# A change to a kernel

A Trainium2 kernel in raw Bass. Each change is traced through the code before it is run; then its result is given, and at the end why.

## The inputs

From the reference program:

~~~python
D_MODEL = 1024
BATCH = 1
SEQ = 256
DEPTH = 2
N_MIXERS = 2
N_SSM_LAYERS = (DEPTH + 1) // 2
N_ATTN_LAYERS = DEPTH // 2
SSM_WIDTH = D_MODEL
SSM_GROUP = 16
SSM_GROUPS = SSM_WIDTH // SSM_GROUP
SSM_STATE = 64
DT_MIN = 1e-3
DT_MAX = 1e-1
HEAD_DIM = 128
N_HEADS = D_MODEL // HEAD_DIM
ATTN_WIDTH = N_HEADS * HEAD_DIM
ROT_DIM = HEAD_DIM // 4
ROPE_THETA = 500000.0
MOBA_BLOCK = 256
MOBA_TOPK = 3
Q_CHUNK = 128
NORM_EPS = 1e-6
MLA_HEADS = 8
MLA_NOPE = 64
MLA_ROPE = 32
MLA_V = 64
MLA_Q_RANK = 256
MLA_KV_RANK = 128
Q_BLOCK = 128
CONV_CH = 512
CONV_WIDTH = 31
RET_HEADS = 4
RET_DK = 128
RET_DV = 256
RET_CHUNK = 128
FFN_HIDDEN = -(-8 * D_MODEL // (3 * 256)) * 256
N_BRANCH = 3
ROPE_BASE = 10000.0
EPS = 1e-6
IN_SPLITS = (MLA_Q_RANK, MLA_KV_RANK, MLA_ROPE, 2 * CONV_CH,
             RET_HEADS * RET_DK, RET_HEADS * RET_DK, RET_HEADS * RET_DV, RET_HEADS * RET_DV,
             N_BRANCH * D_MODEL)
_drawn_inputs = setup_inputs
def setup_inputs(seed=0):
    out = dict(first_inputs(seed))
    for name, value in second_inputs(seed + 1).items():
        if name != "x":
            out[name + "_2"] = value
    return out
def setup_inputs(seed=0):
    import zlib
    import numpy as np
    out = dict(_drawn_inputs(seed))
    spreads = {}
    factors = {'norm_g': 3.538,
     'ssm_a_re': 43.493,
     'ssm_b_glu': 8.0,
     'attn_q_gain': 8.0,
     'attn_k_gain': 8.0,
     'ln_ffn_post_2': 16.783,
     'mla_q_norm_2': 21.819,
     'mla_kv_norm_2': 8.0,
     'conv_ln_g_2': 22.512,
     'conv_ln_b_2': 23.856,
     'ret_gn_g_2': 27.552,
     'ln_mix_post_2': 8.0,
     'ln_ffn_pre_2': 3.658,
     'conv_b_dw_2': 8.0,
     'ret_decay_logits_2': 29.72}
    for name, (base, spread) in spreads.items():
        noise = np.random.default_rng([zlib.crc32(name.encode()), seed]).standard_normal(out[name].shape)
        drawn = base * np.exp(spread * noise) if base else spread * noise
        out[name] = __import__('jax').numpy.asarray(drawn.astype(out[name].dtype))
    for name, factor in factors.items():
        out[name] = (out[name] * factor).astype(out[name].dtype)
    return out
~~~

## The kernel

This version passes the check below. Parts that the changes do not touch are left out, as marked.

~~~python
import math
from contextlib import ExitStack
import numpy as np
import concourse.bass as bass
from concourse import mybir
F32 = mybir.dt.float32
F32R = mybir.dt.float32r
I32 = mybir.dt.int32
ALU = mybir.AluOpType
ACT = mybir.ActivationFunctionType
AX = mybir.AxisListType.X
P = 128
SEQ = 256
TT = SEQ // P
D = 1024
DT = D // P
EPS = 1e-6
GROUPS, GROUP, STATE = 64, 16, 64
SUB = 8
NSUB = SEQ // SUB
Q = GROUPS // 2
PARTS = 4
PQ = Q // PARTS
PCOLS = D // PARTS
JB = P // NSUB
GB = GROUPS // PARTS // JB
HEADS, HD = 8, 128
ROT = HD // 4
DEPTH2 = 2
MLA_H, NOPE, ROPE, MV = 8, 64, 32, 64
MQK = NOPE + ROPE
QR, KVR = 256, 128
CONV, TAPS = 512, 31
PAD = TAPS // 2
RH, RDK, RDV = 4, 128, 256
HID = 2816
HT = HID // P
# ... lines 38 to 98 left out
    base = np.float32(10000.0)
# ... lines 100 to 114 left out
def build(nc, stream, consts, x_in, ssm_ab, ssm_ldt, ssm_bc, rows, qk_gain, positions, decay, conv_p, lat_gain, out):
# ... lines 116 to 120 left out
    with ctx:
        def sb(name, shape, dt=F32, scope=None):
            return (scope or ctx).enter_context(nc.sbuf_tensor(name, shape, dt))
        def sem(name):
            return ctx.enter_context(nc.semaphore(name))
# ... lines 126 to 130 left out
        xT = sb("x_T", [P, TT, D])
        hT = sb("h_T", [P, TT, D])
# ... lines 133 to 138 left out
        lg = sb("log_gamma", [P, 16])
        lgw = sb("log_gamma_work", [P, 6, 16])
# ... lines 141 to 143 left out
        posi = sb("positions_i", [P, TT], I32)
# ... lines 145 to 147 left out
            ab = sb("ssm_ab", [P, 2, Q], F32, s1)
# ... lines 149 to 152 left out
            bc = sb("ssm_bc", [P, 4, GROUP, Q], F32, s1)
# ... lines 154 to 178 left out
            sq = sb("squares", [P, TT, 512], F32, s2)
# ... lines 180 to 190 left out
        with ExitStack() as s4:
# ... lines 192 to 205 left out
            with ExitStack() as s5:
# ... lines 207 to 215 left out
                m_st = sb("m_stat", [P, 2, 8], F32, s5)
# ... lines 217 to 224 left out
        consts_in, x_ld, ssm_in = sem("consts_in"), sem("x_in"), sem("ssm_in")
# ... lines 226 to 231 left out
        turned_lo = sem("turned_lo_made")
        mixed = sem("mixed_ready")
        dt_exp = sem("dt_exp")
        norm_sums = sem("norm_sums")
        norm_roots = sem("norm_roots")
        rows_normed = sem("rows_normed")
        ssm_rates = sem("ssm_rates")
        ssm_mag = sem("ssm_mag")
        decay_abs = sem("decay_abs")
        decay_exp = sem("decay_exp")
# ... lines 242 to 248 left out
        toeplitz_zero = sem("toeplitz_zero")
# ... lines 250 to 263 left out
        gelu_made = sem("gelu_made")
# ... lines 265 to 267 left out
        glu_rows = sem("glu_rows")
        x_updated = sem("x_updated")
# ... lines 270 to 276 left out
        attn_rows = sem("attn_rows")
# ... lines 278 to 316 left out
        ret_rows = sem("ret_rows")
        gate_tanh = sem("gate_tanh")
        mla_weighed = sem("mla_weighed")
# ... lines 320 to 327 stand in the diff
        ffn_tanh = sem("ffn_tanh")
        ffn_rows = sem("ffn_rows")
        decay_in = sem("decay_in")
        ssm_mats_in = sem("ssm_mats_in")
# ... lines 332 to 338 left out
        dve_steps = sem("dve_steps")
        pool_steps = sem("pool_steps")
        u_stored = [sem(f"u_stored{i}") for i in range(2)]
        mix_at, turn_at = {}, {}
# ... lines 343 to 348 left out
        def split_name(name):
            layer = int(name[1]) if name[0] == "L" else 0
            kind = name.split(".", 1)[1] if name[0] == "L" else name
            base = kind.rstrip("0123456789")
            return layer, base, int(kind[len(base):])
        def reader_of(name, t):
            l, kind, i = split_name(name)
            n = 2 * i + t + 1
            return {
# ... lines 358 to 363 left out
                "uq.": (mla_q_copied, 4 * l + n), "ukv.": (mla_v_copied, 4 * l + n),
                "ret.": ((ret_rope_read, 4 * l + n) if i < 2 else (ret_v_copied, 4 * l + n - 4) if i < 4
                         else (ret_g_silu, 4 * l + n - 8)),
# ... lines 367 to 381 stand in the diff
            n = gain_no[name]
            eng.wait_ge(gain_in[n % 2], 16 * (n // 2 + 1))
            return gains[:, n % 2, :]
# ... lines 385 to 399 left out
        def _(pe):
# ... lines 401 to 413 left out
            def run(n):
                nonlocal pos
                for _ in range(n):
                    s = slots[pos]
                    c = table[s["chunk"]]
                    par, w = c["index"] % 2, s["width"]
                    hi, lo, k0 = f_tiles(s["chunk"])
                    first, last = pos == c["first"], pos == c["first"] + c["n"] - 1
                    pe.wait_ge(lo_made, pos + 1)
                    for t in range(TT):
                        if first and acc_user[par]:
                            who, value = reader_of(acc_user[par], t)
                            pe.wait_ge(who, value)
                        for kk in range(s["nk"]):
                            k = k0 + s["k"] + kk
                            wh = w_hi[:, pos % R, kk * w:(kk + 1) * w]
                            wl = w_lo[:, pos % R, kk * w:(kk + 1) * w]
                            xh, xl = (f[:, k, t * P:(t + 1) * P] for f in (hi, lo))
                            o = acc[par][t][:, 0:w]
                            pe.matmul(o, xh, wh, start=first and kk == 0, stop=False)
                            pe.matmul(o, xl, wh, start=False, stop=False)
                            i = pe.matmul(o, xh, wl, start=False, stop=last and kk == s["nk"] - 1)
                    i.then_inc(slot_used, 1)
                    acc_user[par] = s["chunk"]
                    pos += 1
            def mix(name, who, value):
                n = len(mix_at)
                mix_at[name] = (n, pos)
                if mix_user[n % 2]:
# ... lines 443 to 449 stand in the diff
                    if n >= 2:
                        pe.wait_ge(turned_lo, n - 1)
                    for t in range(TT):
                        who, value = ready(t)
                        pe.wait_ge(who, value)
# ... lines 455 to 468 stand in the diff
                    b = mix(f"ssm{qd}.taps{e}", taps_copied, 2 * qd + e + 1)
                    rowsel = slice(64 * e, 64 * e + 64)
                    for q in range(PQ):
                        o = b[:, q * GROUP:(q + 1) * GROUP]
                        pe.matmul(o, bm[rowsel, 0, q, :], bc[rowsel, 2, :, PQ * qd + q], start=True, stop=False)
# ... lines 474 to 482 left out
            for qd in range(PARTS):
# ... lines 484 to 511 left out
                for e in range(2):
# ... lines 513 to 519 left out
                                              stop=(c == 1), skip_group_check=True)
# ... lines 521 to 539 stand in the diff
                    h, done = i - 1, base + i
                    if i < n_heads:
                        b = mix(f"{tag}.qk{i}", qk_copied, done + 1)
                        for n, src in enumerate((src_q, src_k)):
# ... lines 544 to 563 left out
                    if i > 0:
# ... lines 565 to 567 left out
                        for qt in range(TT):
                            for kt in range(TT):
                                x = pe.matmul(b[:, qt * dv:(qt + 1) * dv], probs_t[:, h % 2, qt, kt, :],
                                              src_v(kt, h), start=(kt == 0), stop=(kt == TT - 1))
                        x.then_inc(mixed, 1)
# ... lines 573 to 586 stand in the diff
                pe.wait_ge(conv_glu_rows, TT * (l + 1))
# ... lines 588 to 594 left out
                pe.wait_ge(mla_roped, 2 * TT * (l + 1))
# ... lines 596 to 602 stand in the diff
                    for n, src in enumerate((rqT, rkT)):
                        for t in range(TT):
                            x = pe.transpose(b[:, (2 * n + t) * P:(2 * n + t + 1) * P], src[:, t, h * RDK:(h + 1) * RDK], ident)
# ... lines 606 to 635 left out
                for n in range(2):
# ... lines 637 to 640 left out
                            x = pe.transpose(b[:, kk * SEQ + t * P:kk * SEQ + (t + 1) * P], gt[:, t, k * P:(k + 1) * P], ident)
# ... lines 642 to 667 stand in the diff
                if s >= R:
                    sp.wait_ge(lo_made, s - R + 1)
                src = stream[d["off"]:d["off"] + P * n].rearrange("(p n) -> p n", p=P)
                sp.dma_start(raw[:, s % R, 0:n], src).then_inc(raw_in[s % R], 16)
            sp.wait_ge(x_normed, 4 * DEPTH2)
            sp.dma_start(out, xT[:, :, :]).then_inc(out_stored, 16)
            sp.wait_ge(out_stored, 16)
        @block.scalar
        def _(act):
# ... lines 677 to 689 left out
            def run(n):
                nonlocal pos
                for name, end in chunks_ending(pos, pos + n):
                    splits(end + R - 1)
                    evac(name)
                pos += n
            def turn_hi(name, dst, ktiles, scale=1.0, k0=0):
                for k in range(0, ktiles, 2):
# ... lines 698 to 701 left out
                    act.activation(dst[:, k0 + k:k0 + k + nk, :], tp[n % 2][:, 0:nk * SEQ].rearrange("p (k t) -> p k t", t=SEQ),
                                   ACT.Copy, scale=scale).then_inc(turned_hi, 1)
            last_squares = None
            def squares(src, total, done, value):
                nonlocal last_squares
                if last_squares:
# ... lines 708 to 716 stand in the diff
                cols = slice(i * 512, (i + 1) * 512)
# ... lines 718 to 727 left out
                for t, b in enumerate(banks_of(act, name)):
                    read, value = who[t][0], who[t][1]
# ... lines 730 to 760 left out
                    elif kind == "ret." and i < 4:
                        act.activation(rv[:, t, odd], b, ACT.Copy).then_inc(read, 1)
                    elif kind == "ret.":
                        act.activation(rg[:, t, odd], b, ACT.Tanh, scale=0.5).then_inc(ret_g_tanh, 1)
                    elif kind == "gate.":
# ... lines 766 to 788 stand in the diff
            splits(R - 1)
            turn_hi("hn", f_hi, DT)
# ... lines 791 to 827 left out
            for qd in range(PARTS):
# ... lines 829 to 838 left out
                if qd + 1 < PARTS:
                    taps_and_turned_b(qd + 1)
            gelu_tanh(PARTS - 1)
            turn_hi("y", f_hi, DT, 0.5)
# ... lines 843 to 856 stand in the diff
                    if i < n_heads:
                        b = take(f"{tag}.qk{i}")
                        act.activation(qk[0:dk, i % 2, :], b[0:dk, :], ACT.Copy).then_inc(qk_copied, 1)
                    gap()
                    if i > 0:
                        b = take(f"{tag}.pt{i - 1}")
                        act.activation(probs_t[:, (i - 1) % 2, :, :, :].rearrange("p a b c -> p (a b c)"), b[:, :],
                                       ACT.Copy).then_inc(probs_T_copied, 1)
                    if i < n_heads:
                        b = take(f"{tag}.s{i}")
                        act.wait_ge(max_found, base + i + 1)
                        for t in range(TT):
                            src, col, scale = ((a_s[:, i % 2, t, :], t, 1.0) if masked else
                                               (b[:, t * SEQ:(t + 1) * SEQ], 6 + t, MQK ** -0.5))
# ... lines 871 to 884 stand in the diff
                run(12)
                act.wait_ge(pads_zero, l + 1)
                for n in range(2):
# ... lines 888 to 894 stand in the diff
                for h in range(RH):
                    act.wait_ge(decay_args, RH * l + h + 1)
                    act.activation(r_d[:, h, :, :], r_d[:, h, :, :], ACT.Exp).then_inc(decays_made, 1)
# ... lines 898 to 904 left out
                for n in range(2):
                    b = take(f"L{l}.cn{n}")
                    for kk in range(2):
                        k = 2 * n + kk
                        act.activation(cacc[:, k, :], b[:, kk * SEQ:(kk + 1) * SEQ], ACT.Identity,
                                       scale=cfp[:, k, TAPS + 1:TAPS + 2], bias=cfp[:, k, TAPS + 2:TAPS + 3]).then_inc(conv_affine, 1)
                act.wait_ge(conv_affine, 4 * l + 4)
                flat = cacc[:, :, :].rearrange("p k t -> p (k t)")
                act.activation(junk[:, :], flat, ACT.Tanh, scale=0.5).then_inc(conv_out_tanh, 1)
                act.wait_ge(conv_silu, l + 1)
                act.activation(f_hi[:, 4:8, :].rearrange("p k t -> p (k t)"), flat, ACT.Copy, scale=0.5).then_inc(conv_hi, 1)
                run(4)
                turn_hi(f"L{l}.ro", f_hi, DT, 0.5)
# ... lines 918 to 925 stand in the diff
                        run(4)
# ... lines 927 to 930 left out
        def _(dve):
# ... lines 932 to 946 left out
            def run(n):
                nonlocal pos
                for name, end in chunks_ending(pos, pos + n):
                    splits(end + R - 1)
                    evac(name)
                pos += n
# ... lines 953 to 962 left out
            def stt(o, a, s, b, op0=ALU.mult, op1=ALU.mult):
                return dve.scalar_tensor_tensor(out=o, in0=a, scalar=s, in1=b, op0=op0, op1=op1)
            def tt(o, a, b, op):
                return dve.tensor_tensor(o, a, b, op)
            def ts(o, a, s1_, s2_, op0, op1=None):
                return dve.tensor_scalar(o, a, s1_, s2_, op0, op1) if op1 else dve.tensor_scalar(o, a, s1_, s2_, op0)
            def cmul(o_r, o_i, a_r, a_i, b_r, b_i, w):
# ... lines 970 to 974 left out
                tt(o_r, w[0], w[1], ALU.subtract).then_inc(dve_steps, count())
# ... lines 976 to 985 stand in the diff
                cols = slice(i * 512, (i + 1) * 512)
# ... lines 987 to 993 left out
                    return
# ... lines 995 to 1001 stand in the diff
                for t, b in enumerate(banks_of(dve, name)):
                    read = who[t][0]
                    if kind == "ssm_in.":
                        dve.wait_ge(z_tanh, 2 * (i - 2) + t + 1)
                        stt(zT[:, t, odd], zT[:, t, odd], 1.0, b, ALU.add).then_inc(read, 1)
# ... lines 1007 to 1026 left out
                    elif kind in ("conv_o.", "ret_o."):
                        n = 1 if kind == "conv_o." else 2
                        stt(gat[:, n, t, cols], gat[:, n, t, cols], 1.0, b, ALU.add).then_inc(read, 1)
                        dve.wait_ge(read, who[t][1])
                        x = tt(gat[:, 0, t, cols], gat[:, 0, t, cols], gat[:, n, t, cols], ALU.add)
                        if n == 2:
# ... lines 1033 to 1038 stand in the diff
                        stt(ft[:, i % 2, t, :], ft[:, i % 2, t, :], 1.0, b[:, 0:FCH], ALU.add).then_inc(dve_steps, count())
                        dve.wait_ge(dve_steps, count.n)
                        tt(fh[:, i % 2, t, :], ft[:, i % 2, t, :], b[:, FCH:2 * FCH], ALU.mult).then_inc(read, 1)
                if kind == "glu." and name[0] != "L":
                    for t in range(TT):
                        dve.wait_ge(glu_tanh, 2 * i + t + 1)
                        stt(yT[:, t, cols], junk[:, 512 * t:512 * (t + 1)], 1.0, yT[:, t, cols], ALU.add).then_inc(glu_rows_half, 1)
# ... lines 1046 to 1052 stand in the diff
            dve.wait_ge(consts_in, 16)
            dve.wait_ge(ssm_in, 64)
# ... lines 1055 to 1069 left out
            for w, quarter in ((sin_w, 0.0), (cos_w, 0.25)):
# ... lines 1071 to 1080 left out
                if quarter:
                    ts(w, w, math.pi / 2, None, ALU.add).then_inc(dve_steps, count())
                    dve.wait_ge(dve_steps, count.n)
                last = ts(w, w, PI_IN, -PI_IN, ALU.min, ALU.max)
# ... lines 1085 to 1115 stand in the diff
            dve.tensor_copy(rcs[:, :, :, :].rearrange("p a t n -> p a (t n)"), both[:, :, Q:Q + RDK]).then_inc(dve_steps, count())
# ... lines 1117 to 1124 left out
            for k in range(3):
                src = (c_, sn_) if k == 0 else (par[:, 14, :], par[:, 15, :])
# ... lines 1127 to 1225 left out
            def gelu(qd):
                dve.wait_ge(y_in, 16 * TT * (qd + 1))
                g = gain_row(dve, "d_skip")
                cols = slice(qd * PCOLS, (qd + 1) * PCOLS)
# ... lines 1230 to 1258 left out
            def qk_norm_rope(i):
# ... lines 1260 to 1285 left out
                dve.wait_ge(dve_steps, count.n)
# ... lines 1287 to 1296 stand in the diff
                    gap()
                    if i < n_heads:
                        b = take(f"{tag}.s{i}")
                        sc = b[:, :].rearrange("p (t k) -> p t k", t=TT)
                        m = stt_[:, i % 2, :]
                        if masked:
                            src = a_s[:, i % 2, :, :]
                            mask = cst[:, C_MASK:C_MASK + TT * SEQ].rearrange("p (t k) -> p t k", t=TT)
                            stt(src, sc, HD ** -0.5, mask, ALU.mult, ALU.add).then_inc(scores_masked, 1)
                            dve.wait_ge(scores_masked, base + i + 1)
                            dve.tensor_reduce(m[:, 0:2], src, AX, ALU.max, negate=True).then_inc(max_found, 1)
                        else:
                            dve.tensor_reduce(m[:, 0:2], sc, AX, ALU.max, negate=True).then_inc(dve_steps, count())
                            dve.wait_ge(dve_steps, count.n)
                            ts(m[:, 6:8], m[:, 0:2], MQK ** -0.5, None, ALU.mult).then_inc(max_found, 1)
                    extra(i)
                    gap()
                    if i > 0:
                        h = i - 1
                        dve.wait_ge(probs_made, 2 * (base + h + 1))
                        m = stt_[:, h % 2, :]
                        dve.reciprocal(m[:, 4:6], m[:, 2:4]).then_inc(dve_steps, count())
                        b = take(f"{tag}.o{h}")
                        dve.wait_ge(dve_steps, count.n)
                        for t in range(TT):
                            ts(out_of(t, h), b[:, t * dv:(t + 1) * dv], m[:, 4 + t:5 + t], None, ALU.mult).then_inc(outs_scaled, 1)
            dve.wait_ge(x_updated, 4)
# ... lines 1324 to 1330 stand in the diff
                tt(hT[:, t, :], hT[:, t, :], szT[:, t, :], ALU.mult).then_inc(attn_rows, 1)
            turn_lo("attn_o", f_hi, f_lo, DT, 0.5)
# ... lines 1333 to 1369 left out
            def ret_rope(l, i, t, b, read):
# ... lines 1371 to 1380 left out
                tt(w[3], v[:, :, 0:half], s, ALU.mult).then_inc(read, 1)
# ... lines 1382 to 1397 stand in the diff
                    dve.wait_ge(x_normed, 4 * l)
# ... lines 1399 to 1419 left out
                def extra(i):
                    a, b = TAPS * i // 9, TAPS * (i + 1) // 9
                    mid = (a + b) // 2
# ... lines 1423 to 1429 stand in the diff
                    o = r_d[:, h, :, :].rearrange("p t k -> p (t k)")
                    c = 8 * l + h
                    ts(o, d_f, lg[:, c:c + 1], None, ALU.mult).then_inc(dve_steps, count())
                    dve.wait_ge(dve_steps, count.n)
                    stt(o, d_b, lg[:, c + RH:c + RH + 1], o, ALU.mult, ALU.add).then_inc(decay_args, 1)
# ... lines 1435 to 1490 left out
                stt(f_lo[:, 4:8, :].rearrange("p k t -> p (k t)"), flat, 0.5,
                    f_hi[:, 4:8, :].rearrange("p k t -> p (k t)").bitcast(F32), ALU.mult, ALU.subtract).then_inc(conv_split, 1)
                run(4)
                turn_lo(f"L{l}.ro", f_hi, f_lo, DT, 0.5)
# ... lines 1495 to 1501 stand in the diff
                for c in range(HT // 2 + 1):
                    if c < HT // 2:
                        run(4)
# ... lines 1505 to 1511 stand in the diff
            def tt(o, a, b, op):
                return pool.tensor_tensor(o, a, b, op)
            def load_gain(n):
                if n >= 2:
                    pool.wait_ge(GAINS[n - 2][1], GAINS[n - 2][2])
                pool.dma_start(gains[:, n % 2, :], rows[n, :].partition_broadcast(P)).then_inc(gain_in[n % 2], 16)
            def roots(o, sums, size, done):
                width = o.shape[1]
                pool.tensor_scalar(o, sums, 1.0 / size, EPS, ALU.mult, ALU.add).then_inc(pool_steps, count())
# ... lines 1521 to 1539 stand in the diff
            pool.memset(turn[:, 1, :, 0:1], 0.0).then_inc(pool_steps, count())
            pool.tensor_copy(v[:, 0:2, :], u8).then_inc(pool_steps, count())
            pool.tensor_copy(rho[:, :, :], par[:, 12, :].unsqueeze(2).broadcast_to([P, Q, NSUB])).then_inc(pool_steps, count())
            pool.wait_ge(pool_steps, count.n)
            pool.memset(rho[:, :, 0:1], 0.0).then_inc(pool_steps, count())
# ... lines 1545 to 1599 left out
            for qd in range(PARTS):
# ... lines 1601 to 1603 left out
                for t in range(TT):
                    cols = slice(qd * PCOLS, (qd + 1) * PCOLS)
# ... lines 1606 to 1619 left out
            for l in range(DEPTH2):
# ... lines 1621 to 1640 left out
                roots(r[:, 16:24], r[:, 0:16].rearrange("p (n m) -> p m n", m=2)[:, 1], 1.0, ret_roots)
                load_gain(7 + 5 * l)
# ... lines 1643 to 1653 stand in the diff
                        if l + 1 < DEPTH2:
                            load_gain(9 + 5 * l)
                if l + 1 < DEPTH2:
                    load_gain(10 + 5 * l)
def lay_out(inputs):
    a = {k: np.asarray(v) for k, v in inputs.items()}
    table, slots, total = weight_plan()
    def weights(name):
        l, kind = (int(name[1]), name.split(".", 1)[1]) if name[0] == "L" else (0, name)
        base = kind.rstrip("0123456789")
# ... lines 1664 to 1731 left out
~~~

## The check

Each version is built for the chip and then run in the instruction-level simulator with its race detector on. The run must end, and the outputs must be finite and agree with the reference within bounds. A version can fail by a data race, a semaphore race, a deadlock, NaN or inf, wrong values, a read of memory that it has not written, or a refusal by the build. The simulator fills memory that was never written with NaN and refuses most reads of bytes that still belong to an earlier tile. The race detector takes semaphore waits and drains, with what follows from them, as order. Queue order serves between TensorE's matmuls and transposes, except in the row-tile case below; on another engine it does not order a compute instruction's write after an earlier compute instruction's read, whatever the distance. It also counts as data races, when nothing orders them, two engines on one PSUM bank and 32-partition quadrant, reads included; two matmuls from different row tiles of one tiling mode into one bank and quadrant; and two Pool instructions in which different Q7 cores both read or both write the same 16 partitions, the cores being counted from each operand's start partition. A wait on an engine's compute instruction covers its earlier compute instructions. Most reads of SBUF or PSUM bytes last written under another tensor's name are refused, padding included.

## Change 1, to the kernel above

~~~diff
--- before.py
+++ after.py
@@ -320,8 +320,8 @@
         conv_weighed = sem("conv_weighed")
         ret_weighed = sem("ret_weighed")
         merged = sem("merged")
-        mix_copied = sem("mix_copied")
-        ffn_copied = sem("ffn_copied")
+        mix_scaled = sem("mix_scaled")
+        ffn_scaled = sem("ffn_scaled")
         post_sums = sem("post_sums")
         post_roots = sem("post_roots")
         x_normed = sem("x_normed")
@@ -367,15 +367,15 @@
                 "gate.": (gate_tanh, 12 * l + n),
                 "mla_o.": (mla_weighed, 4 * l + n), "conv_o.": (conv_weighed, 4 * l + n),
                 "ret_o.": (ret_weighed, 4 * l + n),
-                "out.": (mix_copied, 4 * l + n), "down.": (ffn_copied, 4 * l + n),
+                "out.": (mix_scaled, 4 * l + n), "down.": (ffn_scaled, 4 * l + n),
                 "ffn.": (ffn_rows, HT * l + n),
             }[kind]
         GAINS = [("norm0", rows_normed, 2), ("d_skip", gelu_made, 4), ("b_glu", glu_biased, 4),
                  ("norm1", rows_normed, 4)]
         for l in range(DEPTH2):
             GAINS += [(f"L{l}.mix_pre", rows_normed, 6 + 4 * l), (f"L{l}.gn", ret_rows, 2 * l + 2),
-                      (f"L{l}.mix_post", x_normed, 4 * l + 2), (f"L{l}.ffn_pre", rows_normed, 8 + 4 * l),
-                      (f"L{l}.ffn_post", x_normed, 4 * l + 4)]
+                      (f"L{l}.mix_post", mix_scaled, 4 * l + 4), (f"L{l}.ffn_pre", rows_normed, 8 + 4 * l),
+                      (f"L{l}.ffn_post", ffn_scaled, 4 * l + 4)]
         gain_no = {g[0]: n for n, g in enumerate(GAINS)}
         gain_in = [sem(f"gain_in{i}") for i in range(2)]
         def gain_row(eng, name):
@@ -443,7 +443,7 @@
                     pe.wait_ge(mix_user[n % 2][0], mix_user[n % 2][1])
                 mix_user[n % 2] = (who, value)
                 return mx[n % 2]
-            def turn(name, ktiles, src, ready):
+            def turn(name, ktiles, src, ready, feeds=False):
                 for k in range(0, ktiles, 2):
                     n = len(turn_at)
                     turn_at[f"{name}.{k // 2}"] = (n, pos)
@@ -455,14 +455,19 @@
                         for kk in range(min(2, ktiles - k)):
                             i = pe.transpose(tp[n % 2][:, kk * SEQ + t * P:kk * SEQ + (t + 1) * P], src(t, k + kk), ident)
                     i.then_inc(turned, 1)
+                    if feeds and k >= 4:
+                        run(1)
+                if feeds:
+                    for back in range(min(2, ktiles // 2) - 1, -1, -1):
+                        pe.wait_ge(turned_lo, len(turn_at) - back)
+                        run(1)
             def split_made():
                 pe.wait_ge(turned_lo, len(turn_at))
             def tiles_of(tensor):
                 return lambda t, k: tensor[:, t, k * P:(k + 1) * P]
             pe.wait_ge(consts_in, 16)
-            turn("hn", DT, tiles_of(hT), lambda t: (rows_normed, t + 1))
-            split_made()
-            run(8)
+            turn("hn", DT, tiles_of(hT), lambda t: (rows_normed, t + 1), True)
+            run(4)
             def taps_and_turned_b(qd):
                 pe.wait_ge(b_mats_made, qd + 1)
                 for e in range(2):
@@ -521,19 +526,16 @@
                     i.then_inc(mixed, 1)
                 if qd + 1 < PARTS:
                     taps_and_turned_b(qd + 1)
-            turn("y", DT, tiles_of(yT), lambda t: (gelu_made, PARTS))
-            split_made()
-            run(8)
-            turn("yg", DT, tiles_of(yT), lambda t: (glu_rows, 2 + t + 1))
-            split_made()
-            run(8)
-            turn("h1", DT, tiles_of(hT), lambda t: (rows_normed, 2 + t + 1))
-            split_made()
-            run(16)
-            def heads(tag, n_heads, dk, dv, src_q, src_k, src_v, qk, probs, probs_t, base, masked, v_ready, spare):
+            turn("y", DT, tiles_of(yT), lambda t: (gelu_made, PARTS), True)
+            run(4)
+            turn("yg", DT, tiles_of(yT), lambda t: (glu_rows, 2 + t + 1), True)
+            run(4)
+            turn("h1", DT, tiles_of(hT), lambda t: (rows_normed, 2 + t + 1), True)
+            run(12)
+            def heads(tag, n_heads, dk, dv, src_q, src_k, src_v, qk, probs, probs_t, base, masked, v_ready, spare, per_gap):
                 def fill_gap():
                     nonlocal spare
-                    n = min(2, spare)
+                    n = min(per_gap, spare)
                     run(n)
                     spare -= n
                 for i in range(n_heads + 1):
@@ -573,14 +575,12 @@
             pe.wait_ge(attn_qk_roped, 8)
             heads("attn", HEADS, HD, HD, lambda t, h: qT[:, t, h * HD:(h + 1) * HD],
                   lambda t, h: kT[:, t, h * HD:(h + 1) * HD], lambda t, h: vT[:, t, h * HD:(h + 1) * HD],
-                  a_qk, a_p, a_pt, 0, True, lambda h: 2 * (h // 4) + 2, 16)
-            turn("attn_o", DT, tiles_of(hT), lambda t: (attn_rows, t + 1))
-            split_made()
-            run(8)
+                  a_qk, a_p, a_pt, 0, True, lambda h: 2 * (h // 4) + 2, 16, 1)
+            turn("attn_o", DT, tiles_of(hT), lambda t: (attn_rows, t + 1), True)
+            run(4)
             for l in range(DEPTH2):
-                turn(f"L{l}.h", DT, tiles_of(hT), lambda t: (rows_normed, 4 + 4 * l + t + 1))
-                split_made()
-                run(12)
+                turn(f"L{l}.h", DT, tiles_of(hT), lambda t: (rows_normed, 4 + 4 * l + t + 1), True)
+                run(8)
                 turn(f"L{l}.lat", 3, tiles_of(cnT), lambda t: (lat_rows, 2 * l + t + 1))
                 split_made()
                 run(12)
@@ -596,7 +596,7 @@
                 pe.wait_ge(mla_v_copied, 4 * (l + 1))
                 heads(f"L{l}.mla", MLA_H, MQK, MV, lambda t, h: mq[:, t, h, :], lambda t, h: mk[:, t, h, :],
                       lambda t, h: mv[:, t, h, :], m_qk, m_p, m_pt, HEADS + MLA_H * l, False,
-                      lambda h: 4 * (l + 1), 36)
+                      lambda h: 4 * (l + 1), 36, 2)
                 pe.wait_ge(ret_roped, 2 * TT * (l + 1))
                 for h in range(RH):
                     b = mix(f"L{l}.rqk{h}", ret_qk_copied, RH * l + h + 1)
@@ -642,26 +642,28 @@
                     x.then_inc(mixed, 1)
                 pe.wait_ge(conv_split, l + 1)
                 run(4)
-                turn(f"L{l}.ro", DT, tiles_of(hT), lambda t: (ret_rows, 2 * l + t + 1))
-                split_made()
-                run(8)
-                turn(f"L{l}.merged", DT, lambda t, k: gat[:, 0, t, k * P:(k + 1) * P], lambda t: (merged, 4 * (l + 1)))
-                split_made()
-                run(8)
-                turn(f"L{l}.h2", DT, tiles_of(hT), lambda t: (rows_normed, 6 + 4 * l + t + 1))
-                split_made()
+                turn(f"L{l}.ro", DT, tiles_of(hT), lambda t: (ret_rows, 2 * l + t + 1), True)
+                run(4)
+                turn(f"L{l}.merged", DT, lambda t, k: gat[:, 0, t, k * P:(k + 1) * P], lambda t: (merged, 4 * (l + 1)), True)
+                run(4)
+                turn(f"L{l}.h2", DT, tiles_of(hT), lambda t: (rows_normed, 6 + 4 * l + t + 1), True)
                 for c in range(HT // 2 + 1):
-                    if c < HT // 2:
+                    if 0 < c < HT // 2:
                         run(4)
                     if c > 0:
                         turn(f"L{l}.hid{c - 1}", 2, lambda t, k: fh[:, (c - 1) % 2, t, k * P:(k + 1) * P],
                              lambda t: (ffn_rows, HT * l + 2 * c - 1 + t))
+                run(10)
                 split_made()
-                run(22)
+                run(12)
             assert pos == NS, (pos, NS)
         @block.sync
         def _(sp):
             sp.dma_start(xT[:, :, :], x_in).then_inc(x_ld, 16)
+            sp.dma_start(ab[:, :, :], ssm_ab).then_inc(ssm_in, 16)
+            for e in range(2):
+                sp.dma_start(pdt[64 * e:64 * e + 64, :], ssm_ldt[e, :].partition_broadcast(STATE)).then_inc(ssm_in, 16)
+            sp.dma_start(posi[:, :], positions).then_inc(ssm_in, 16)
             sp.dma_start(cst[:, :], consts).then_inc(consts_in, 16)
             for s, d in enumerate(slots):
                 n = d["nk"] * d["width"]
@@ -708,9 +710,10 @@
                     act.wait_ge(last_squares[0], last_squares[1])
                 act.activation(junk[:, 0:src.shape[1]], src, ACT.Square, accum_out=total).then_inc(done, 1)
                 last_squares = (done, value)
-            def square_sums(name):
+            def square_sums(name, ready, value):
                 a = stats_of(name, 4)
                 for t in range(TT):
+                    act.wait_ge(ready, value + t)
                     squares(xT[:, t, :], a[:, t:t + 1], norm_sums, 2 * NORMS.index(name) + t + 1)
             def evac(name):
                 l, kind, i = split_name(name)
@@ -766,23 +769,18 @@
                         act.activation(gat[:, i // 2, t, odd], b, ACT.Tanh, scale=0.5).then_inc(read, 1)
                     elif kind in ("out.", "down."):
                         a = stats_of(f"L{l}.{kind}post", 8)
-                        act.activation(hT[:, t, cols], b, ACT.Copy).then_inc(read, 1)
-                        act.wait_ge(read, value)
-                        squares(hT[:, t, cols], a[:, 2 * t + i:2 * t + i + 1], post_sums,
+                        squares(b, a[:, 2 * t + i:2 * t + i + 1], post_sums,
                                 8 * l + (kind == "down.") * 4 + 2 * i + t + 1)
                     elif kind == "ffn.":
                         n = HT * l + 2 * i + t
                         if n >= 4:
                             act.wait_ge(ffn_rows, n - 3)
                         act.activation(ft[:, i % 2, t, :], b[:, 0:FCH], ACT.Tanh, scale=0.5).then_inc(ffn_tanh, 1)
+            square_sums("hn", x_ld, 15)
             act.wait_ge(ssm_in, 64)
             act.activation(pdt[:, :], pdt[:, :], ACT.Exp).then_inc(dt_exp, 1)
-            act.wait_ge(x_ld, 16)
-            square_sums("hn")
             act.wait_ge(ssm_rates, 1)
             act.activation(par[:, 2, :], par[:, 0, :], ACT.Exp).then_inc(ssm_mag, 1)
-            act.wait_ge(decay_abs, 1)
-            act.activation(lgw[:, 1, :], lgw[:, 0, :], ACT.Exp, scale=-1.0).then_inc(decay_exp, 1)
             act.wait_ge(angles, 1)
             flat = sw[:, :, :, :].rearrange("p a q k -> p (a q k)")
             act.activation(flat[:, 2 * N_ANG:4 * N_ANG], flat[:, 2 * N_ANG:4 * N_ANG], ACT.Sin).then_inc(sines, 1)
@@ -843,14 +841,13 @@
             run(8)
             turn_hi("yg", f_hi, DT, 0.125)
             run(8)
-            act.wait_ge(x_updated, 4)
-            square_sums("h1")
+            square_sums("h1", x_updated, 3)
             turn_hi("h1", f_hi, DT)
             run(16)
-            def heads(tag, n_heads, dk, qk, probs, probs_t, stt, base, masked, spare):
+            def heads(tag, n_heads, dk, qk, probs, probs_t, stt, base, masked, spare, per_gap):
                 def gap():
                     nonlocal spare
-                    n = min(2, spare)
+                    n = min(per_gap, spare)
                     run(n)
                     spare -= n
                 for i in range(n_heads + 1):
@@ -871,14 +868,13 @@
                             act.activation(probs[:, i % 2, t, :], src, ACT.Exp, bias=stt[:, i % 2, col:col + 1], scale=scale,
                                            accum_out=stt[:, i % 2, 2 + t:3 + t]).then_inc(probs_made, 1)
                     gap()
-            heads("attn", HEADS, HD, a_qk, a_p, a_pt, a_st, 0, True, 16)
+            act.wait_ge(decay_abs, 1)
+            act.activation(lgw[:, 1, :], lgw[:, 0, :], ACT.Exp, scale=-1.0).then_inc(decay_exp, 1)
+            heads("attn", HEADS, HD, a_qk, a_p, a_pt, a_st, 0, True, 16, 1)
             turn_hi("attn_o", f_hi, DT, 0.5)
             run(8)
-            act.wait_ge(x_updated, 8)
             for l in range(DEPTH2):
-                if l > 0:
-                    act.wait_ge(x_normed, 4 * l)
-                square_sums(f"L{l}.h")
+                square_sums(f"L{l}.h", *((x_normed, 4 * l - 1) if l else (x_updated, 7)))
                 turn_hi(f"L{l}.h", f_hi, DT)
                 run(12)
                 turn_hi(f"L{l}.lat", c_hi, 3)
@@ -888,7 +884,7 @@
                     b = take(f"L{l}.cin{n}")
                     act.activation(cp[:, 2 * n:2 * n + 2, PAD:PAD + SEQ], b[:, :].rearrange("p (k t) -> p k t", t=SEQ),
                                    ACT.Copy, scale=0.5).then_inc(conv_in, 1)
-                heads(f"L{l}.mla", MLA_H, MQK, m_qk, m_p, m_pt, m_st, HEADS + MLA_H * l, False, 36)
+                heads(f"L{l}.mla", MLA_H, MQK, m_qk, m_p, m_pt, m_st, HEADS + MLA_H * l, False, 36, 2)
                 for h in range(RH):
                     b = take(f"L{l}.rqk{h}")
                     act.activation(r_qk[:, h, :], b[:, :], ACT.Copy).then_inc(ret_qk_copied, 1)
@@ -918,8 +914,7 @@
                 run(8)
                 turn_hi(f"L{l}.merged", f_hi, DT, 0.5)
                 run(8)
-                act.wait_ge(x_normed, 4 * l + 2)
-                square_sums(f"L{l}.h2")
+                square_sums(f"L{l}.h2", x_normed, 4 * l + 1)
                 turn_hi(f"L{l}.h2", f_hi, DT)
                 for c in range(HT // 2 + 1):
                     if c < HT // 2:
@@ -976,10 +971,10 @@
                 tt(o_i, w[2], w[3], ALU.add).then_inc(dve_steps, count())
                 dve.wait_ge(dve_steps, count.n)
             def apply_norm(no, gain):
-                dve.wait_ge(norm_roots, no + 1)
                 g = gain_row(dve, gain)
                 a = stats_of(NORMS[no], 4)
                 for t in range(TT):
+                    dve.wait_ge(norm_roots, 2 * no + t + 1)
                     stt(hT[:, t, :], xT[:, t, :], a[:, 2 + t:3 + t], g).then_inc(rows_normed, 1)
             def evac(name):
                 l, kind, i = split_name(name)
@@ -995,7 +990,7 @@
                 if kind == "uq." and i == 1:
                     mla_rope(l)
                     return
-                if (kind in ("uq.", "ukv.", "gate.", "out.", "down.") or (kind == "ssm_in." and i < 2)
+                if (kind in ("uq.", "ukv.", "gate.") or (kind == "ssm_in." and i < 2)
                         or (kind == "attn_in." and i < 6) or (kind == "ret." and 2 <= i < 4)
                         or (kind == "glu." and name[0] == "L" and i == 0)):
                     return
@@ -1033,6 +1028,10 @@
                             x.then_inc(merged, 1)
                         else:
                             x.then_inc(dve_steps, count())
+                    elif kind in ("out.", "down."):
+                        dve.wait_ge(post_sums, 8 * l + (kind == "down.") * 4 + 2 * i + t + 1)
+                        g = gain_row(dve, f"L{l}.mix_post" if kind == "out." else f"L{l}.ffn_post")
+                        tt(hT[:, t, cols], b, g[:, cols], ALU.mult).then_inc(read, 1)
                     elif kind == "ffn.":
                         n = HT * l + 2 * i + t
                         dve.wait_ge(ffn_tanh, n + 1)
@@ -1046,7 +1045,6 @@
                         dve.wait_ge(glu_rows_half, 2 * i + t + 1)
                         tt(yT[:, t, cols], yT[:, t, cols], zT[:, t, cols], ALU.mult).then_inc(glu_rows, 1)
             dve.memset(minus_half[:, :], -0.5).then_inc(minus_half_set, 1)
-            dve.memset(mm[:, :, :], 0.0).then_inc(toeplitz_zero, 1)
             dve.memset(pw[:, 0, 0, :], 1.0).then_inc(dve_steps, count())
             dve.memset(pw[:, 1, 0, :], 0.0).then_inc(dve_steps, count())
             dve.memset(st[:, :, :, 0:1], 0.0).then_inc(dve_steps, count())
@@ -1085,31 +1083,9 @@
                 if not quarter:
                     last.then_inc(dve_steps, count())
             last.then_inc(angles, 1)
-            dve.wait_ge(decay_in, 16)
-            ts(lgw[:, 2, :], lgw[:, 5, :], -1.0, None, ALU.mult).then_inc(dve_steps, count())
-            dve.wait_ge(dve_steps, count.n)
-            tt(lgw[:, 0, :], lgw[:, 2, :], lgw[:, 5, :], ALU.max).then_inc(decay_abs, 1)
             apply_norm(0, "norm0")
             turn_lo("hn", f_hi, f_lo, DT)
-            dve.wait_ge(decay_exp, 1)
-            e_, s_, s2_, p_ = (lgw[:, k, :] for k in (1, 2, 3, 4))
-            ts(p_, e_, 2.0, None, ALU.add).then_inc(dve_steps, count())
-            dve.wait_ge(dve_steps, count.n)
-            dve.reciprocal(s2_, p_).then_inc(dve_steps, count())
-            dve.wait_ge(dve_steps, count.n)
-            tt(s_, e_, s2_, ALU.mult).then_inc(dve_steps, count())
-            dve.wait_ge(dve_steps, count.n)
-            tt(s2_, s_, s_, ALU.mult).then_inc(dve_steps, count())
-            dve.wait_ge(dve_steps, count.n)
-            ts(p_, s2_, 1.0 / 21, None, ALU.mult).then_inc(dve_steps, count())
-            dve.wait_ge(dve_steps, count.n)
-            for k in range(19, 1, -2):
-                stt(p_, p_, 1.0 / k, s2_, ALU.add, ALU.mult).then_inc(dve_steps, count())
-                dve.wait_ge(dve_steps, count.n)
-            stt(p_, p_, 1.0, s_, ALU.add, ALU.mult).then_inc(dve_steps, count())
-            ts(e_, lgw[:, 5, :], 0.0, None, ALU.min).then_inc(dve_steps, count())
-            dve.wait_ge(dve_steps, count.n)
-            stt(lg[:, :], p_, -2.0, e_, ALU.mult, ALU.add).then_inc(dve_steps, count())
+            dve.memset(mm[:, :, :], 0.0).then_inc(toeplitz_zero, 1)
             dve.wait_ge(sines, 1)
             dve.wait_ge(ssm_mag, 1)
             both = flat[:, 2 * N_ANG:4 * N_ANG].rearrange("p (a n) -> p a n", a=2)
@@ -1287,10 +1263,10 @@
                 for t in range(TT):
                     tt(v[t][:, :, 0:half], w[t][0], w[t][1], ALU.subtract).then_inc(dve_steps, count())
                     tt(v[t][:, :, half:ROT], w[t][2], w[t][3], ALU.add).then_inc(attn_qk_roped, 1)
-            def heads(tag, n_heads, dv, stt_, base, masked, out_of, spare, extra):
+            def heads(tag, n_heads, dv, stt_, base, masked, out_of, spare, per_gap, extra):
                 def gap():
                     nonlocal spare
-                    n = min(2, spare)
+                    n = min(per_gap, spare)
                     run(n)
                     spare -= n
                 for i in range(n_heads + 1):
@@ -1324,7 +1300,30 @@
             apply_norm(1, "norm1")
             turn_lo("h1", f_hi, f_lo, DT)
             run(16)
-            heads("attn", HEADS, HD, a_st, 0, True, lambda t, h: hT[:, t, h * HD:(h + 1) * HD], 16, lambda i: None)
+            dve.wait_ge(decay_in, 16)
+            ts(lgw[:, 2, :], lgw[:, 5, :], -1.0, None, ALU.mult).then_inc(dve_steps, count())
+            dve.wait_ge(dve_steps, count.n)
+            tt(lgw[:, 0, :], lgw[:, 2, :], lgw[:, 5, :], ALU.max).then_inc(decay_abs, 1)
+            dve.wait_ge(decay_exp, 1)
+            e_, s_, s2_, p_ = (lgw[:, k, :] for k in (1, 2, 3, 4))
+            ts(p_, e_, 2.0, None, ALU.add).then_inc(dve_steps, count())
+            dve.wait_ge(dve_steps, count.n)
+            dve.reciprocal(s2_, p_).then_inc(dve_steps, count())
+            dve.wait_ge(dve_steps, count.n)
+            tt(s_, e_, s2_, ALU.mult).then_inc(dve_steps, count())
+            dve.wait_ge(dve_steps, count.n)
+            tt(s2_, s_, s_, ALU.mult).then_inc(dve_steps, count())
+            dve.wait_ge(dve_steps, count.n)
+            ts(p_, s2_, 1.0 / 21, None, ALU.mult).then_inc(dve_steps, count())
+            dve.wait_ge(dve_steps, count.n)
+            for k in range(19, 1, -2):
+                stt(p_, p_, 1.0 / k, s2_, ALU.add, ALU.mult).then_inc(dve_steps, count())
+                dve.wait_ge(dve_steps, count.n)
+            stt(p_, p_, 1.0, s_, ALU.add, ALU.mult).then_inc(dve_steps, count())
+            ts(e_, lgw[:, 5, :], 0.0, None, ALU.min).then_inc(dve_steps, count())
+            dve.wait_ge(dve_steps, count.n)
+            stt(lg[:, :], p_, -2.0, e_, ALU.mult, ALU.add).then_inc(dve_steps, count())
+            heads("attn", HEADS, HD, a_st, 0, True, lambda t, h: hT[:, t, h * HD:(h + 1) * HD], 16, 1, lambda i: None)
             dve.wait_ge(outs_scaled, 2 * HEADS)
             dve.wait_ge(attn_z_silu, 4)
             for t in range(TT):
@@ -1382,16 +1381,13 @@
                 dve.wait_ge(read, 4 * l + 2 * i + t + 1)
                 tt(o[:, :, 0:half], w[0], w[1], ALU.subtract).then_inc(dve_steps, count())
                 tt(o[:, :, half:RDK], w[2], w[3], ALU.add).then_inc(ret_roped, 1)
-            def residual(no, l, kind, gain):
+            def residual(no, l, kind):
                 a = stats_of(f"L{l}.{kind}post", 8)
-                dve.wait_ge(post_roots, no + 1)
-                g = gain_row(dve, gain)
-                for t in range(TT):
-                    stt(hT[:, t, :], hT[:, t, :], a[:, 6 + t:7 + t], g).then_inc(dve_steps, count())
-                scaled = count.n
-                for t in range(TT):
-                    dve.wait_ge(dve_steps, scaled - 1 + t)
-                    tt(xT[:, t, :], xT[:, t, :], hT[:, t, :], ALU.add).then_inc(x_normed, 1)
+                done = (mix_scaled if kind == "out." else ffn_scaled)
+                dve.wait_ge(done, 4 * (l + 1))
+                for t in range(TT):
+                    dve.wait_ge(post_roots, 2 * no + t + 1)
+                    stt(xT[:, t, :], hT[:, t, :], a[:, 6 + t:7 + t], xT[:, t, :], ALU.mult, ALU.add).then_inc(x_normed, 1)
             for l in range(DEPTH2):
                 dve.wait_ge(x_updated, 8)
                 if l > 0:
@@ -1423,7 +1419,7 @@
                     taps(a, mid)
                     splits(pos + R)
                     taps(mid, b)
-                heads(f"L{l}.mla", MLA_H, MV, m_st, HEADS + MLA_H * l, False, lambda t, h: mo[:, t, h, :], 36, extra)
+                heads(f"L{l}.mla", MLA_H, MV, m_st, HEADS + MLA_H * l, False, lambda t, h: mo[:, t, h, :], 36, 2, extra)
                 d_f, d_b = cst[:, C_DF:C_DB], cst[:, C_DB:C_INVR]
                 dve.wait_ge(mixed, mix_at[f"L{l}.mla.o7"][0] + 1)
                 for h in range(RH):
@@ -1495,7 +1491,7 @@
                 run(8)
                 turn_lo(f"L{l}.merged", f_hi, f_lo, DT, 0.5)
                 run(8)
-                residual(2 * l, l, "out.", f"L{l}.mix_post")
+                residual(2 * l, l, "out.")
                 dve.wait_ge(x_normed, 4 * l + 2)
                 apply_norm(3 + 2 * l, f"L{l}.ffn_pre")
                 turn_lo(f"L{l}.h2", f_hi, f_lo, DT)
@@ -1505,7 +1501,7 @@
                     if c > 0:
                         turn_lo(f"L{l}.hid{c - 1}", h2_hi, h2_lo, 2, 0.5, 2 * (c - 1))
                 run(22)
-                residual(2 * l + 1, l, "down.", f"L{l}.ffn_post")
+                residual(2 * l + 1, l, "down.")
         @block.gpsimd
         def _(pool):
             count = Count()
@@ -1521,19 +1517,16 @@
                 pool.wait_ge(pool_steps, count.n)
                 tt(o, o, minus_half[:, 0:width], ALU.pow).then_inc(done, 1)
             def roots_of_norm(no):
-                pool.wait_ge(norm_sums, 2 * no + 2)
                 a = stats_of(NORMS[no], 4)
-                roots(a[:, 2:4], a[:, 0:2], D, norm_roots)
+                for t in range(TT):
+                    pool.wait_ge(norm_sums, 2 * no + t + 1)
+                    roots(a[:, 2 + t:3 + t], a[:, t:t + 1], D, norm_roots)
             load_gain(0)
-            pool.dma_start(ab[:, :, :], ssm_ab).then_inc(ssm_in, 16)
-            for e in range(2):
-                pool.dma_start(pdt[64 * e:64 * e + 64, :], ssm_ldt[e, :].partition_broadcast(STATE)).then_inc(ssm_in, 16)
-            pool.dma_start(posi[:, :], positions).then_inc(ssm_in, 16)
-            pool.dma_start(lgw[:, 5, :], decay.partition_broadcast(P)).then_inc(decay_in, 16)
-            pool.dma_start(bc[:, :, :, :], ssm_bc).then_inc(ssm_mats_in, 16)
-            load_gain(1)
             pool.wait_ge(minus_half_set, 1)
             roots_of_norm(0)
+            pool.dma_start(bc[:, :, :, :], ssm_bc).then_inc(ssm_mats_in, 16)
+            pool.dma_start(lgw[:, 5, :], decay.partition_broadcast(P)).then_inc(decay_in, 16)
+            load_gain(1)
             u8, v = par[:, 14:16, :], ev
             pool.wait_ge(turn_base, 1)
             pool.memset(turn[:, 0, :, 0:1], 1.0).then_inc(pool_steps, count())
@@ -1643,11 +1636,11 @@
                 for kind in ("out.", "down."):
                     a = stats_of(f"L{l}.{kind}post", 8)
                     no = 2 * l + (kind == "down.")
-                    pool.wait_ge(post_sums, 4 * (no + 1))
-                    v = a[:, 0:4].rearrange("p (t c) -> p c t", c=2)
-                    tt(a[:, 4:6], v[:, 0], v[:, 1], ALU.add).then_inc(pool_steps, count())
-                    pool.wait_ge(pool_steps, count.n)
-                    roots(a[:, 6:8], a[:, 4:6], D, post_roots)
+                    for t in range(TT):
+                        pool.wait_ge(post_sums, 4 * no + 3 + t)
+                        tt(a[:, 4 + t:5 + t], a[:, 2 * t:2 * t + 1], a[:, 2 * t + 1:2 * t + 2], ALU.add).then_inc(pool_steps, count())
+                        pool.wait_ge(pool_steps, count.n)
+                        roots(a[:, 6 + t:7 + t], a[:, 4 + t:5 + t], D, post_roots)
                     if kind == "out.":
                         load_gain(8 + 5 * l)
                         roots_of_norm(3 + 2 * l)
~~~

### Trace

1. Hunks in order.
 - Semaphores: `mix_copied`/`ffn_copied` become `mix_scaled`/`ffn_scaled`, in `reader_of` and as GAINS releases of `mix_post`/`ffn_post`.
 - PE `turn(..., feeds)`: runs slots between transposes. Touches `tp`, `f_hi`, `f_lo`, `turned_lo`, `lo_made`, `acc`.
 - PE call sites: run counts cut by 4; `heads` takes `per_gap`; the FFN tail is split 10 + 12.
 - SP: takes the four `ssm_in` loads from Pool.
 - ACT: `square_sums` waits per t; `out.`/`down.` squares straight from PSUM; the `lgw` Exp moves.
 - DVE: `norm_roots` per t; `out.`/`down.` multiply PSUM by the gain into `hT`; `mm` memset and decay block move; `residual` becomes one `stt` per t.
 - Pool: roots per t; loads reordered.

2. Slot size behind `feeds`. L.h produces 416 + 1024 + 3072 + 3072 columns, 15 chunks; 4 slots per chunk puts `run(12)` on the first three chunks, and `down.` with 22 k-tiles in 2 chunks over `run(22)` has 11 slots each. So a slot holds nk = 2 k-tiles, as one turn does.
 With base B turns earlier, the k=4 turn has n=B+2 and waits `turned_lo, n - 1` = B+1, so turn B is split; `run(1)` reads k 0,1. At k=6 the wait is B+2 and slot 1 reads k 2,3. Then `len(turn_at) - back` is B+3 and B+4 for slots 2 and 3. Every read is covered.
 Totals: 4+4=8, 4+12=16, 4+8=12, and for FFN the skipped c=0 replaces the four fed slots.

3. Can the mid-turn `run(1)` hang? At hn, slot 0 waits `lo_made, 1` before the k=6 transposes are issued, while DVE's `turn_lo("hn")` needs those transposes. DVE's weight splitting must therefore supply slot 0 no later than in `turn_lo`. ACT calls `splits(R - 1)` before `turn_hi("hn")`. The body of DVE's `turn_lo` and the body of `splits` are left out. `turn_at` keeps `(n, pos)`, and pos has an evident use only if turns keep splits up to the PE position, but that is not printed. No cycle is shown.
 At later turns each earlier `run` called `splits(end + R - 1)`, so R-1 slots are ready; slot 0 is among them.

4. Bank release for fed slots: `acc_user` waits the evacuation two chunks back. At merged those are `ret_o.` chunks, whose evacuations precede `merged` itself; at h2, `out.` chunks, whose `mix_scaled` precedes `residual` and so `rows_normed`. No cycle.

5. FFN tail: `run(10)` before `split_made()`. Slot 9 of `down.` reads k 18,19, made by hid9. The hid10 turn has n=N and waits N-1, covering up to hid8 only. Does anything order hid9? Slot 9 waits `lo_made` for itself. DVE, in the last FFN chunk ending at E, calls `splits(end + R - 1)`, reaching down slots 0..R-2; then it does hid9 and hid10, then `run(22)`. With R at most 10, slot 9 is split after hid9 in DVE's stream, and a wait on an engine's compute instruction covers its earlier compute instructions. Each ring slot costs 3 x 4 KiB per partition, so R=11 would take 132 KiB beside `h2_hi`/`h2_lo` (44 KiB), `ft`, `fh` (8), `xT`, `hT`, `f_hi`, `f_lo` (32), `gains` (8) and `junk` (4): 228 KiB, over the 224 KiB that the Trainium skill's SBUF page gives. R is thus at most 10. This closes, granting that `lo_made` is DVE's, as the name pair with `turned_lo` suggests. Slot 10 follows `split_made`.

6. `per_gap` 1 for attention: 9 iterations, two gaps each on ACT and DVE, 18 ≥ 16. Chunk 4 (v, heads 0 to 3) ends at the fourth gap, the second of i=1. DVE takes `o0` after that gap. PE's fill positions are left out; with the same order as ACT (gap, pt, s, gap) `o0` comes after its end. For h=4, chunk 5 ends at gap 8, in i=3, ahead of i=5.

7. `out.`: ACT squares `b`, incrementing `post_sums` to 8l+1..4; DVE waits the same number, so the two never read one bank at once; PE waits DVE's `mix_scaled`. Transitively ACT's read is before PE's overwrite. `b` in PSUM, `g` in SBUF and `hT` in SBUF are legal for DVE, with one PSUM input.
 `hT` had been read by the ro transposes; out matmuls are later on PE and DVE waits for them. For `down.`, the h2 transposes precede likewise. `junk` reuse from one Square to the next is held by `last_squares`.

8. `residual` waits `done` at 4(l+1), then `post_roots` 2no+t+1, before reading `hT` and `a`. Pool waits `post_sums` 4no+3+t: for t=0 that is i=1,t=0, so both column halves of t=0 exist; t=1 needs 4no+4. The sum is `a[2t] + a[2t+1]`, as the old rearrangement gave. Per-t `roots` wait on `pool_steps` between, so increments come in order. `xT` is overwritten after ACT's squares (norm_sums → roots → DVE) and DVE's own `apply_norm` reads (rows_normed → PE → evacuation). `x_normed` still ends at 8 for the store.

9. Gains: `load_gain(8+5l)` now waits `mix_scaled` 4l+4, which needs `mix_post` n=6+5l, whose load precedes 7+5l. `load_gain(10+5l)` waits `ffn_scaled` 4l+4 after Pool's down roots. `ffn_post` is loaded before them. No cycle.

10. Decay block: `decay_in` was issued early by Pool; DVE posts `decay_abs` after `run(16)`, ACT's Exp follows its own `run(16)`, DVE waits `decay_exp`, both before heads. `lg` is read only after later `dve_steps` waits. `mm` zeroing keeps `toeplitz_zero`. `ssm_in` is still waited at 64 over four loads. Closed.

11. `square_sums("h1", x_updated, 3)` waits 3 then 4; `x_updated` counts per (i, t), so 3 is i=1,t=0. `x_normed` 4l-1 and 4l+1 fit likewise.
 For hn, `square_sums("hn", x_ld, 15)` waits 15 for t=0. The only increment on `x_ld` is `then_inc(x_ld, 16)`. The Trainium skill's DMA page says that a chip's DMA counts up by engine, so 15 does not prove the data landed. On the chip this is a true hazard, reaching `xT[:, 0, :]` on ACT. In the check, the instruction carries one increment of 16, and a value of 15 can be met only by it; a detector that takes that increment as one event orders the read. Only if the completion is modelled as sixteen steps is this a data race.

12. Weighing: the riskiest access is ACT's first read of `xT` under a wait of 15, closed in the check only by the single `then_inc(x_ld, 16)`. Second is the hn fed slot, whose split lines are hidden. The PSUM sharing closes at the DVE wait on `post_sums`. The forecast is a pass, with a data race on `xT` as the main alternative.

Verdict before the run: it passes the check (chance of passing: 66 in 100).

### Result

The version failed with a semaphore race.

~~~text
SemaphoreRace: Activation (I-7850) waits for semaphore $101 x_in >= 15, which can be met part-way through SP (I-7082) (incremented it to 16): on hardware the wait may pass before all of it has landed.
~~~

## Trying a fix

Step 11 of the trace found this fault. ACT's `square_sums("hn", x_ld, 15)` waits for 15 on `x_in`, while SP's one load raises it to 16 by engine completions. Both rows need 16, and `value + t` must not ask for 17.

~~~diff
--- before.py
+++ after.py
@@ -711,8 +711,8 @@
                 act.activation(junk[:, 0:src.shape[1]], src, ACT.Square, accum_out=total).then_inc(done, 1)
                 last_squares = (done, value)
-            def square_sums(name, ready, value):
+            def square_sums(name, ready, value, step=1):
                 a = stats_of(name, 4)
                 for t in range(TT):
-                    act.wait_ge(ready, value + t)
+                    act.wait_ge(ready, value + step * t)
                     squares(xT[:, t, :], a[:, t:t + 1], norm_sums, 2 * NORMS.index(name) + t + 1)
             def evac(name):
@@ -777,5 +777,5 @@
                             act.wait_ge(ffn_rows, n - 3)
                         act.activation(ft[:, i % 2, t, :], b[:, 0:FCH], ACT.Tanh, scale=0.5).then_inc(ffn_tanh, 1)
-            square_sums("hn", x_ld, 15)
+            square_sums("hn", x_ld, 16, 0)
             act.wait_ge(ssm_in, 64)
             act.activation(pdt[:, :], pdt[:, :], ACT.Exp).then_inc(dt_exp, 1)
~~~

Both rows of `hn` now wait for the full 16 of the only load on `x_ld`, and no wait asks for 17. The other calls keep their step of 1 over compute increments. No space and no increment is added. What remains is a fault that this one hid: the fed slot inside `turn("hn")` rests on left-out split code, and the statistics, taps and bank orders are partly unprinted. A pass is more likely than not. Chance of passing: 72 in 100.

The patched version passed the check.

The run confirms that both waits for the full 16 remove the race, and that nothing hidden behind it fails the check; the patched version was not run on a chip. The patch cures the fault. It gives up only the per-tile start at hn, which one load of both tiles never offered safely; two loads, each with its own semaphore, would be the other place to mend. The reordered loads and fed slots passed together, and no run tested one alone.

## Why change 1 failed

The Trainium skill's DMA page gives the deciding rule: each participating engine adds 1 when its share lands, HWDGE adds 16 − k at once, and only the full 16 means that all data has landed. A chip would be harmed: one engine's partitions of `xT` may still be unwritten at the first Square. Before the change, `act.wait_ge(x_ld, 16)` stood ahead of `square_sums("hn")`.

The trace in hindsight. Step 11 met the fault and dismissed it. It noted that 15 does not prove the data landed and called this "a true hazard" on a chip, then assumed that "a detector that takes that increment as one event orders the read". Nothing printed supports that, and the run refutes it. Step 12's "closed in the check only by the single `then_inc(x_ld, 16)`" rests on the same assumption and is false too. Step 11's fallback and step 12's alternative, a data race, also named the wrong class.

Step 11's claim that the `h1` and `x_normed` waits fit stands: `x_normed` is raised by 1 at a time, and the patched version keeps both sets of waits.

Step 7 holds: DVE's wait on `post_sums` keeps ACT and DVE apart on each tile's bank, since both use the same count.

Step 3 left its question on `splits` open; the patched version keeps those lines and ran to the end, so no deadlock arose there in the simulator. Step 5's bound on R rests on unprinted allocations and remains an estimate.

To carry over. When a wait is split into per-tile thresholds counting up to the old value, check the increment's size: a threshold strictly inside a DMA's increment of 16 does not show that all the data has landed, and the check reports it as a semaphore race.
